# A change to a kernel

A Trainium2 kernel in raw Bass. Each change is traced through the code before it is run; then its result is given, and at the end why.

## The inputs

From the reference program:

~~~python
D_MODEL = 1024
BATCH = 1
SEQ = 256
DEPTH = 2
GRID_W = 64
CTX_LEN = 256
ROPE_THETA = 10000.0
NORM_EPS = 1e-6
SUBLN_EPS = 1e-5
LN_EPS = 1e-5
Q_BLOCK = 128
A_GROUPS = 8
A_WIDTH = D_MODEL // 2
A_GROUP_DIM = A_WIDTH // A_GROUPS
A_CHUNK = 128
B_HEADS = 4
B_HEAD_DIM = 64
B_V_DIM = 2 * B_HEAD_DIM
B_WIDTH = B_HEADS * B_V_DIM
B_QK = B_HEADS * 2 * B_HEAD_DIM
EVEN_IN = 3 * A_WIDTH + 2 * B_QK + 2 * B_WIDTH
EVEN_MIX = A_WIDTH + B_WIDTH
EVEN_SPLITS = (A_WIDTH, 2 * A_WIDTH, 3 * A_WIDTH, 3 * A_WIDTH + B_QK,
               3 * A_WIDTH + 2 * B_QK, 3 * A_WIDTH + 2 * B_QK + B_WIDTH)
C_HEADS = 8
C_NOPE = 128
C_ROPE = 64
C_V = 128
C_Q_RANK = 256
C_KV_RANK = 128
C_WIDTH = C_HEADS * C_V
ODD_IN = C_Q_RANK + C_KV_RANK + C_ROPE + C_WIDTH
ODD_SPLITS = (C_Q_RANK, C_Q_RANK + C_KV_RANK, C_Q_RANK + C_KV_RANK + C_ROPE)
N_EVEN = (DEPTH + 1) // 2
N_ODD = DEPTH // 2
F32 = jnp.float32
HEAD_DIM = 64
HEADS_A = 8
HEADS_B = 8
HEADS_C = 8
WIDTH = HEADS_A * HEAD_DIM
def setup_inputs(seed=0):
    out = dict(first_inputs(seed))
    for name, value in second_inputs(seed + 1).items():
        if name != "x":
            out[name + "_2"] = value
    return out
def setup_inputs(seed=0):
    import zlib
    import numpy as np
    out = dict(_drawn_inputs(seed))
    spreads = {}
    factors = {'norm_w': 8.0,
     'ada_b': 5.768,
     'a_bs': 8.0,
     'a_ln_w': 8.0,
     'a_ln_b': 8.0,
     'b_lq1': 8.0,
     'b_lk1': 4.053,
     'b_lq2': 189.136,
     'b_lk2': 8.0,
     'b_subln_w': 8.0,
     'c_q_norm_w': 8.0,
     'c_wq_b': 2.697,
     'c_kv_norm_w': 8.0,
     'final_w': 2.702,
     'norm_gain_2': 4.118,
     'forget_bias_2': 2.866}
    for name, (base, spread) in spreads.items():
        noise = np.random.default_rng([zlib.crc32(name.encode()), seed]).standard_normal(out[name].shape)
        drawn = base * np.exp(spread * noise) if base else spread * noise
        out[name] = __import__('jax').numpy.asarray(drawn.astype(out[name].dtype))
    for name, factor in factors.items():
        out[name] = (out[name] * factor).astype(out[name].dtype)
    return out
~~~

## The kernel

This version passes the check below. Parts that the changes do not touch are left out, as marked.

~~~python
from contextlib import ExitStack
import numpy as np
import concourse.bass as bass
import concourse.mybir as mybir
F32 = mybir.dt.float32
F32R = mybir.dt.float32r
I32 = mybir.dt.int32
ALU = mybir.AluOpType
ACT = mybir.ActivationFunctionType
AX_X = mybir.AxisListType.X
P = 128
D = 1024
KT = D // P
SEQ = 256
TOK = 512
LAT, CTX = slice(0, SEQ), slice(SEQ, TOK)
NORMED, EARLY = (LAT, CTX), (CTX, LAT)
# ... lines 18 to 28 left out
HEADS, HEAD_DIM, WIDTH = 8, 64, 512
IDX0 = 12 * WIDTH
MISC0 = IDX0 + 512
N_FEW = 8 + 8
N_SMALL = 64 + N_FEW
# ... lines 34 to 43 left out
K_AXC, K_AXS, K_PRC, K_PRS, K_ID, K_MASK, K_CUM, K_END = 0, 256, 512, 768, 1024, 1152, 1408, 1664
# ... lines 45 to 95 left out
    last = {"av": "act", "au": "act", "bv": "act", "bq": "act", "bk": "act", "az": "dve", "bz": "dve", "eout": "dve",
            "ckv": "act", "kr": "act", "cq": "act", "cz": "dve", "oout": "dve",
            "qi": "act", "q": "act", "k": "act", "g": "dve", "out": "dve"}
# ... lines 99 to 121 left out
ADA_COLS = 256
ADA_FIRST, ADA_ALL, NADA_RAW = 8, 24, 4
# ... lines 124 to 240 left out
TB, NT2 = len(TR1), len(TR2)
# ... lines 242 to 245 left out
assert NT2 % 2 == 0 and len(TR1_OF) == TB and len(TR2_OF) == NT2
assert L1_PAIR[L1_IN - 1] == NPAIR1 - 1
def weight_source(t, name, i, layer=None):
# ... lines 249 to 278 left out
    if name == "misc":
        return cols(w, MISC0, N_SMALL)
# ... lines 281 to 298 left out
def build_program(nc, t, out):
    with ExitStack() as ctx:
        def sb(name, shape, dt=F32):
            return ctx.enter_context(nc.sbuf_tensor(name, shape, dt))
        def ps(name, shape):
            return ctx.enter_context(nc.psum_tensor(name, shape, F32))
        def sem(name):
            return ctx.enter_context(nc.semaphore(name))
        with nc.sbuf_tensor("ada_raw", [P, NADA_RAW, KT, ADA_COLS], F32) as ada_raw, \
# ... lines 308 to 314 stand in the diff
        w_hi, w_lo = sb("w_hi", [P, NSPLIT, WEL], F32R), sb("w_lo", [P, NSPLIT, WEL], F32R)
        work = sb("work", [P, 12288])
        const = sb("const", [P, K_END])
        ones = sb("ones", [P, P])
        vec = sb("vec", [P, V_END])
        mod = sb("mod", [P, 2, NADA, 2])
        amod = sb("amod", [P, 2, 2, KT])
        cond = sb("cond", [P, KT, 2])
        pick2 = sb("pick2", [P, 2])
        scr = sb("scr", [P, 2, TOK])
        tanh = sb("tanh", [P, 2, TOK])
        expd = sb("expd", [P, 2, TOK])
        prob = sb("prob", [P, 2, TOK])
        prob_t = sb("prob_t", [P, 2, TOK])
        rope = sb("rope", [P, 2, SEQ])
        terms2 = sb("terms2", [P, 2, SEQ])
        shuf, cosx = terms2[:, 0, :], terms2[:, 1, :]
        ntmp = sb("ntmp", [P, 4, SEQ])
        rs_v = ntmp[:, 0:2, :].rearrange("p a n -> p (a n)")
        rs_t = terms2[:, :, :].rearrange("p a n -> p (a n)")
        rs = sb("rs", [P, TOK])
        col = sb("col", [P, 4, 4])
        gain2_0 = sb("gain2_0", [P, KT])
        small = sb("small", [P, 64])
        lamt = tanh[:, 0, 0:4 * B_HEAD_DIM].rearrange("p (j d) -> p j d", j=4)
        lnst = sb("lnst", [P, 4, 8])
        eps_rms, eps_ln = sb("eps_rms", [P, 1]), sb("eps_ln", [P, 1])
        ident = const[:, K_ID:K_ID + P]
        mask = const[:, K_MASK:K_MASK + SEQ]
        cum = const[:, K_CUM:K_CUM + SEQ]
# ... lines 345 to 363 left out
        mix_o = [w[:, 0:C_HEADS * SEQ].rearrange("p (h n) -> p h n", h=C_HEADS) for w in (m_hi, m_lo)]
        ckv_o, cq_o = expd[:, 0, :], expd[:, 1, :].rearrange("p (k n) -> p k n", k=2)
        kvn_hi, kvn_lo = m_hi[:, 2048:2560], m_lo[:, 2048:2560]
        cqn_hi = m_hi[:, 2560:3072].rearrange("p (k n) -> p k n", k=2)
        cqn_lo = m_lo[:, 2560:3072].rearrange("p (k n) -> p k n", k=2)
# ... lines 369 to 380 left out
        lf_rows = work[:, 11264:11264 + 2 * N_DECAY].rearrange("p (i c) -> p i c", i=2)
        decay_rest = work[:, 11648:11904]
        wf = work[:, 11904:11936].rearrange("p (i c) -> p i c", i=2)
        lf = work[:, 11936:11952].rearrange("p (i c) -> p i c", i=2)
        lfa = work[:, 11952:11968].rearrange("p (i c) -> p i c", i=2)
        top8 = work[:, 12000:12016]
# ... lines 387 to 393 stand in the diff
        fbias = sb("fbias", [P, LAYERS_2, HEADS])
# ... lines 395 to 403 stand in the diff
        landed = [sem(f"landed{i}") for i in range(NRAW)]
        x_in = [sem(f"x_in{n}") for n in range(4)]
        vec_in, ident_in, const_in, ws_in, ln_in, lam_in, misc_in, stored = (
            sem("vec_in"), sem("ident_in"), sem("const_in"), sem("ws_in"), sem("ln_in"), sem("lam_in"),
            sem("misc_in"), sem("stored"))
        ones_set, eps_set, lam_set = sem("ones_set"), sem("eps_set"), sem("lam_set")
        lam_exp = sem("lam_exp")
        cond_t, cond_set, cond_zero = sem("cond_t"), sem("cond_set"), sem("cond_zero")
        ada_in = [[sem(f"ada_in{half}{j}") for j in range(NADA_RAW)] for half in range(2)]
# ... lines 413 to 417 left out
        tr_done, tr_free = sem("tr_done"), sem("tr_free")
# ... lines 419 to 424 left out
        act_step, dve_step = sem("act_step"), sem("dve_step")
# ... lines 426 to 439 left out
        ctx_bank = [sc[:, 1, 0:SEQ], tr[:, 0, 0:SEQ], tr[:, 1, 0:SEQ]]
        ctx_sums, ctx_rows = ac[:, 2:4], sc[:, 1, CTX]
        q_sums, kv_sums = ac[:, 8:10], ac[:, 16:20]
        q_stat, kv_stat = lnst[:, 0:3, 0:2], lnst[:, 0:3, 4:8]
        misc_hi, misc_lo, misc_mm, misc_set = sem("misc_hi"), sem("misc_lo"), sem("misc_mm"), sem("misc_set")
# ... lines 445 to 453 left out
        last_mean, last_root = sem("last_mean"), sem("last_root")
        block = ctx.enter_context(nc.Block())
        def bank(g):
            return pj[:, g % NBANK, :]
        def layer_gain(lay, k):
            c = V_GAIN2 + KT * lay + k
# ... lines 460 to 467 stand in the diff
            use = TB + lay * NT2 + TR2_OF[("mt", (half, n))]
            tiles = (slice(None), slice(4 * half, 4 * half + 4), token_tile(EARLY[lay], n))
            return use, tr[:, use % 2, :].rearrange("p (m q) -> p m q", m=4), h_hi[tiles], h_lo[tiles]
        def y_bank(i, half):
            return (tr, sc)[half][:, i, :]
# ... lines 473 to 492 left out
        def ada_bank(n):
            if n >= ADA_FIRST:
                return bank(G1_OF[("ada", n)]), bank(G1_OF[("adat", n)])
            place = (sc[:, 1, :], ac[:, :])[n % 2]
# ... lines 497 to 530 left out
        def split_pieces(r):
            name, n = chunk_at(r), flat_len(r)
            src, (hi, lo) = raw[:, r % NRAW, :], split_slot(r)
            if name == "kr":
                twice = src[:, 0:n].rearrange("p (k a m) -> p k a m", k=KT, a=1).broadcast_to([P, KT, 2, C_ROPE])
# ... lines 536 to 549 left out
        def _(sp):
            sp.dma_start(const[:, K_ID:K_ID + P], t["consts"][:, K_ID:K_ID + P]).then_inc(ident_in, 16)
# ... lines 552 to 560 left out
            def load_ada(n):
                if n >= NADA_RAW:
                    sp.wait_ge(*sums_ready(n - NADA_RAW))
                q = ADA_QUANTUM[n]
                c0 = ADA_COLS * (q % 12)
                src = t["ada_w"][q // 12].rearrange("(k p) m -> p k m", p=P)[:, :, c0:c0 + ADA_COLS]
                for half in range(2):
                    tiles = slice(4 * half, 4 * half + 4)
                    sp.dma_start(ada_raw[:, n % NADA_RAW, tiles, :], src[:, tiles, :])\
                        .then_inc(ada_in[half][n % NADA_RAW], 16)
# ... lines 571 to 578 left out
            for r in range(3, RB + LAYERS_2 * C2):
# ... lines 580 to 582 left out
                if r == 6:
                    for a, b in ((0, K_ID), (K_ID + P, K_END)):
                        sp.dma_start(const[:, a:b], t["consts"][:, a:b]).then_inc(const_in, 16)
                    for j, name in enumerate(("b_lq1", "b_lk1", "b_lq2", "b_lk2")):
                        sp.dma_start(lamt[:, j, :], t[name].broadcast_to([P, B_HEAD_DIM])).then_inc(lam_in, 16)
                    for lay in range(LAYERS_2):
                        sp.dma_start(fbias[:, lay, :], t["forget_bias_2"][lay:lay + 1].broadcast_to([P, HEADS]))\
                            .then_inc(lam_in, 16)
                    sp.dma_start(lnw, t["a_ln_w"].broadcast_to([P, A_WIDTH])).then_inc(ln_in, 16)
                    sp.dma_start(lnb, t["a_ln_b"].broadcast_to([P, A_WIDTH])).then_inc(ln_in, 16)
                    by_half = t["a_bs"][0].rearrange("(m e) q -> e m q", e=2)
                    for e in range(2):
                        sp.dma_start(bias_s.rearrange("p (m q) -> p m q", m=4)[64 * e:64 * e + 64],
                                     by_half[e:e + 1].broadcast_to([64, 4, P])).then_inc(ln_in, 16)
# ... lines 597 to 603 left out
        def _(pool):
            pool.memset(cond32[:], 0.0).then_inc(cond_zero, 1)
# ... lines 606 to 608 left out
            pool.wait_ge(tr_done, TB)
            pool.dma_start(misc_raw, weight_source(t, "misc", 0, 0)).then_inc(misc_in, 16)
            for lay in range(1, LAYERS_2):
                pool.wait_ge(misc_lo, lay)
                pool.dma_start(misc_raw, weight_source(t, "misc", 0, lay)).then_inc(misc_in, 16)
        @block.scalar
        def _(act):
# ... lines 616 to 620 left out
            def split_hi(r):
# ... lines 622 to 626 left out
                for src, hi, _ in split_pieces(r):
                    last = nc.scalar.activation(hi, src, ACT.Copy)
# ... lines 629 to 633 left out
            def norm_hi(u, k, cols, shift):
                act.wait_ge(n_tmp, u + 1)
                if shift is None:
                    nc.scalar.activation(h_hi[:, k, cols], ntmp[:, u % 4, :], ACT.Copy).then_inc(n_hi, 1)
                else:
                    nc.scalar.activation(h_hi[:, k, cols], ntmp[:, u % 4, :], ACT.Identity,
                                         bias=shift).then_inc(n_hi, 1)
            def turned(use, dst, src):
                act.wait_ge(tr_done, use + 1)
                nc.scalar.activation(dst, src, ACT.Copy).then_inc(tr_free, 1)
            def early_h_hi(lay, k):
                if k == 0 and lay == 0:
                    act.wait_ge(gain_set, 1)
                nc.scalar.activation(h_hi[:, k, EARLY[lay]], x_t[:, k, LAT], ACT.Copy, scale=layer_gain(lay, k))\
                    .then_inc(early_hi, 1)
            def misc_split_hi(lay):
                act.wait_ge(misc_in, 16 * (lay + 1))
                for src, hi, _ in misc_split:
                    last = nc.scalar.activation(hi, src, ACT.Copy)
                last.then_inc(misc_hi, 1)
            def ada_evacuate(n):
# ... lines 655 to 658 left out
                nc.scalar.activation(ada_rows[:, n % 2, :], ada_bank(n)[0][:, 0:ADA_COLS], ACT.Copy).then_inc(signal, 1)
# ... lines 660 to 668 left out
            act.wait_ge(tr_free, 1)
# ... lines 670 to 696 left out
            def l0_turned(use):
# ... lines 698 to 711 left out
                else:
# ... lines 713 to 716 left out
                    nc.scalar.activation(expd[:, i % 2, :], src, ACT.Copy, scale=subln).then_inc(tr_free, 1)
            def rope_input(i, dst_scale, src):
                if i >= 2:
                    act.wait_ge(rope_out, i - 1)
                nc.scalar.activation(rope[:, i % 2, :], src, ACT.Copy, scale=dst_scale).then_inc(rope_in, 1)
            def l0_evacuate(c):
# ... lines 723 to 730 left out
                elif kind == "bv":
                    nc.scalar.activation(scr[:, i % 2, :], src, ACT.Copy).then_inc(freed["act"], 1)
                elif kind in ("bq", "bk"):
# ... lines 734 to 737 left out
                    nc.scalar.activation(dst[:, i, CTX], src[:, CTX], ACT.Copy, scale=scale).then_inc(freed["act"], 1)
# ... lines 739 to 753 left out
            def product_hi(i):
                n = MIX_ORDER.index(i)
                act.wait_ge(pr_set, n + 1)
                nc.scalar.activation(m_hi[:, TOK * i:TOK * i + TOK], prod_e[:, n % NMIX, :], ACT.Copy).then_inc(m_hi_set, 1)
            n_turn = TR1_OF[("av", 0)]
            for s in range(L0_IN + L0_DRAIN):
# ... lines 760 to 762 left out
                for u in L0_UNITS.get(s - 2, []):
                    act.wait_ge(pv_done, slot_units(L0_UNITS, u)[-1] + 1)
                    nc.scalar.activation(o_e[:, u // 4, P * (u % 4):P * (u % 4) + P], ac[:, P * (u % 4):P * (u % 4) + P],
                                         ACT.Copy).then_inc(o_set, 1)
# ... lines 767 to 801 left out
            for m in range(KT + 1):
                if m >= 1:
                    cols = slice(0, TOK) if m <= HALVED else LAT
# ... lines 805 to 826 left out
            def l1_turned(use):
                kind, i = TR1[use]
                src = tr[:, use % 2, :]
                act.wait_ge(pv_done, 16 + i // 2)
                turned(use, prob_t[:, i % 2, :], src)
            def l1_evacuate(c):
                for kind, i, engine in chunk_groups(*L1_CHUNKS[c]):
# ... lines 834 to 838 left out
                    if kind == "ckv":
                        act.wait_ge(lat_mm, 1)
                        nc.scalar.activation(scr[:, 0, :], src, ACT.Square).then_inc(lat_sq, 1)
                        nc.scalar.activation(ckv_o, src, ACT.Copy).then_inc(freed["act"], 1)
                    elif kind == "cq":
                        nc.scalar.activation(scr[:, i, 0:SEQ], src[:, 0:SEQ], ACT.Square).then_inc(lat_sq, 1)
                        nc.scalar.activation(cq_o[:, i, :], src[:, 0:SEQ], ACT.Copy).then_inc(freed["act"], 1)
                    elif kind == "kr":
                        rope_input(8, 1.0, src[:, LAT])
                        nc.scalar.activation(kr_o[:, CTX], src[:, CTX], ACT.Copy).then_inc(freed["act"], 1)
# ... lines 849 to 852 left out
                    elif kind == "kn":
                        nc.scalar.activation(kn_o[:, i, :], src, ACT.Copy).then_inc(freed["act"], 1)
                    elif kind == "qn":
                        nc.scalar.activation(qn_o[:, i, :], src[:, 0:SEQ], ACT.Copy, scale=MLA_SCALE).then_inc(freed["act"], 1)
                    elif kind == "qr":
                        j = 9 + i
                        act.wait_ge(rope_out, j - 1)
                        nc.scalar.activation(rope[:, j % 2, :], src[:, 0:SEQ], ACT.Copy, scale=MLA_SCALE)\
                            .then_inc(freed["act"], 1)
            for s in range(L1_IN + L1_DRAIN):
                if 1 <= s < L1_FREE:
                    split_hi(C0 + s + AHEAD)
                while n_turn < TB and TURNS1[n_turn][0] == s - 1 and TR1[n_turn][0] not in PROBS:
# ... lines 866 to 868 left out
                if p is not None:
                    heads, q = slice(p // 2 * 2, p // 2 * 2 + 2), slice(P * (p % 2), P * (p % 2) + P)
                    act.wait_ge(pr_set, 8 + p + 1)
                    nc.scalar.activation(mix_o[0][:, heads, q], prod_o[:, :, q], ACT.Copy).then_inc(m_hi_set, 1)
                if 1 <= s <= L1_IN:
                    l1_evacuate(s - 1)
                if s == LAT_SLOT + 1:
                    act.wait_ge(lat_tmp, 3)
                    nc.scalar.activation(kvn_hi, ntmp[:, 0:2, :].rearrange("p a n -> p (a n)"), ACT.Copy).then_inc(lat_hi, 1)
                if s in L1_NORM:
                    l1_norm_hi(max(KT, L1_NORM[s][0] - 1), L1_NORM[s][1] - 1)
                if s == LAT_SLOT:
                    act.wait_ge(lat_tmp, 2)
                    nc.scalar.activation(cqn_hi, ntmp[:, 2:4, :], ACT.Copy).then_inc(lat_hi, 1)
                if s == L1_IN:
                    split_hi(C0 + s + AHEAD)
                while n_turn < TB and TURNS1[n_turn][0] == s and TR1[n_turn][0] in PROBS:
# ... lines 886 to 908 left out
            for lay in range(LAYERS_2):
                def h_evacuate(c):
                    for kind, i, _ in chunk_groups(*B2_CHUNKS[c]):
# ... lines 912 to 916 left out
                        if kind == "qi":
                            nc.scalar.activation(qi_h[:, i, :], src, ACT.Copy).then_inc(freed["act"], 1)
                        elif kind in ("q", "k"):
                            scale = QK_SCALE if kind == "q" else 1.0
                            if BRANCH_ORDER[i // 4] == FORGET:
                                dst = q_h if kind == "q" else k_h
                                nc.scalar.activation(dst[:, i % NQK, :], src, ACT.Copy, scale=scale).then_inc(freed["act"], 1)
                            else:
                                h_rope_input(rope_free(i), kind == "k", scale, src)
                        elif kind == "v":
# ... lines 927 to 929 left out
                            nc.scalar.activation(v_h[:, n, :], bank(g), ACT.Copy).then_inc(freed["act"], 1)
# ... lines 931 to 943 left out
                def h_rope_input(n, place, scale, src):
                    act.wait_ge(rope_out, ROPES1 + lay * ROPES2 + n)
                    nc.scalar.activation(rope[:, int(place), :], src, ACT.Copy, scale=scale).then_inc(freed["act"], 1)
                def h_turned(use):
                    kind, i = TR2[use]
                    at = TB + lay * NT2 + use
                    src = tr[:, (TB + use) % 2, :]
                    if kind == "misc":
                        turned(at, wf, src[:, 0:2 * N_FEW].rearrange("p (i c) -> p i c", i=2))
                    elif kind == "cf":
                        turned(at, decay_rest[0:N_DECAY, :], src[0:N_DECAY, 0:SEQ])
                    elif kind == "mt":
                        _, tiles, hi, _ = merge_turned(lay, *i)
                        act.wait_ge(tr_done, at + 1)
                        nc.scalar.activation(hi, tiles, ACT.Copy, scale=0.5).then_inc(tr_free, 1)
                    else:
                        if i >= 2:
# ... lines 961 to 970 stand in the diff
                        h_turned(n_turn2)
                        n_turn2 += 1
                    t = PAIR_SLOT.get(s - 3)
                    if t is not None:
                        act.wait_ge(pv2_done, lay * NTRIP + t + 1)
                        nc.scalar.activation(o_h[:, t, :], ac[:, SEQ * (t % 2):SEQ * (t % 2) + SEQ], ACT.Copy).then_inc(o2_set, 1)
                    if s >= 2 and s - 2 < C2 and s <= B2_IN + 1 and B2_CHUNKS[s - 2][0] == "g":
                        i = B2_CHUNKS[s - 2][1]
                        act.wait_ge(og_set, lay * NTRIP + i + 1)
                        nc.scalar.activation(g_hi[:, i, :], ntmp[:, 2 * (i % 2) + 1, :], ACT.Copy).then_inc(g_hi_set, 1)
# ... lines 981 to 1003 left out
                    if t is not None:
                        for u in (2 * t, 2 * t + 1):
                            if u >= 2:
                                act.wait_ge(tr_done, TB + lay * NT2 + TR2_OF[("p", u - 2)] + 1)
# ... lines 1008 to 1013 left out
                        for u in (2 * t, 2 * t + 1):
                            act.wait_ge(recip_set, lay * 24 + u + 1)
                            for i, (a, b) in enumerate(((0, 128), (128, 384))):
                                j = 16 + 2 * (u % 4) + i
                                nc.scalar.activation(expd[:, u % 2, a:b], expd[:, u % 2, a:b], ACT.Copy, scale=small[:, j:j + 1])\
                                    .then_inc(prob2_set, 1)
                for m in range(KT + 1):
                    if 1 <= m < KT:
                        split_hi(pos(B2_IN + m, lay) + AHEAD)
                    if m >= 1:
# ... lines 1024 to 1029 left out
                        if lay == LAYERS_2 - 1:
                            nc.scalar.activation(y_cm[:, m - 1, :], x_t[:, m - 1, LAT], ACT.Copy,
# ... lines 1032 to 1036 left out
            for i in range(2):
                nc.scalar.activation(y_tok[:, i, 512:1024], y_bank(i, 1), ACT.Copy, scale=col[:, 2, i:i + 1]).then_inc(y_act, 1)
# ... lines 1039 to 1041 left out
        def _(dve):
# ... lines 1043 to 1103 left out
            def norm_lo(u, k, cols, shift):
                dve.wait_ge(n_hi, u + 1)
                hi = h_hi[:, k, cols].bitcast(F32)
                if shift is None:
                    nc.vector.tensor_tensor(h_lo[:, k, cols], ntmp[:, u % 4, :], hi, ALU.subtract).then_inc(n_lo, 1)
                else:
                    nc.vector.scalar_tensor_tensor(h_lo[:, k, cols], ntmp[:, u % 4, :], shift, hi, ALU.add,
# ... lines 1111 to 1119 left out
            def rotate_two(src, dst, cos, sin, shuffle):
                dve.wait_ge(rope_out, rotations[0])
                rotations[0] += 1
                cos2, sin2 = (table.rearrange("p (a n) -> p a n", a=1).broadcast_to([P, 2, SEQ]) for table in (cos, sin))
# ... lines 1124 to 1127 left out
            ax_cos, ax_sin = const[:, K_AXC:K_AXC + SEQ], const[:, K_AXS:K_AXS + SEQ]
            pr_cos, pr_sin = const[:, K_PRC:K_PRC + SEQ], const[:, K_PRS:K_PRS + SEQ]
            def early_h_lo(lay, k):
                dve.wait_ge(early_hi, lay * KT + k + 1)
                nc.vector.scalar_tensor_tensor(h_lo[:, k, EARLY[lay]], x_t[:, k, LAT], layer_gain(lay, k),
                                               h_hi[:, k, EARLY[lay]].bitcast(F32), ALU.mult, ALU.subtract).then_inc(early_lo, 1)
            def misc_split_lo(lay):
                dve.wait_ge(misc_hi, lay + 1)
                for src, hi, lo in misc_split:
# ... lines 1137 to 1146 left out
            nc.vector.tensor_scalar(cond32[:, :, 0:2], cond[:], 0.5, None, ALU.mult).then_inc(cond_set, 1)
            def ada_finish(n):
# ... lines 1149 to 1152 left out
                bias = vec[:, col:col + 2].rearrange("p (e a) -> p e a", a=1).broadcast_to([P, 2, 2])
# ... lines 1154 to 1233 left out
            def head_rsqrt(j):
                dve.wait_ge(tr_free, TR1_OF[("hs", j)] + 1)
# ... lines 1236 to 1241 left out
            def head_end(h):
                dve.wait_ge(tr_free, TR1_OF[("hr", h)] + 1)
                dve.wait_ge(hs_gated, h + 1)
                nc.vector.tensor_tensor(product_place(4 + h), o_e[:, h, :], expd[:, h % 2, :], ALU.mult).then_inc(pr_set, 1)
            for s in range(L0_IN + L0_DRAIN):
# ... lines 1247 to 1265 left out
                if s == LN_STAT:
                    dve.wait_ge(tr_free, TR1_OF[("av", 3)] + 1)
# ... lines 1268 to 1363 left out
            def l1_evacuate(c):
                for kind, i, _ in chunk_groups(*L1_CHUNKS[c]):
# ... lines 1366 to 1369 left out
                    elif kind == "qr":
                        dve.wait_ge(*freed_at(g, None))
                        rotate(rope[:, (9 + i) % 2, :], qr_o[:, i, :], ax_cos, ax_sin, AX_SHUFFLE)
# ... lines 1373 to 1383 left out
            for s in range(L1_IN + L1_DRAIN):
# ... lines 1385 to 1410 left out
                if p is not None:
                    heads, q = slice(p // 2 * 2, p // 2 * 2 + 2), slice(P * (p % 2), P * (p % 2) + P)
# ... lines 1413 to 1427 left out
                if p is not None:
                    heads, q = slice(p // 2 * 2, p // 2 * 2 + 2), slice(P * (p % 2), P * (p % 2) + P)
                    dve.wait_ge(pv_done, 16 + p + 1)
                    nc.vector.scalar_tensor_tensor(
                        prod_o[:, :, q], ac[:, SEQ * (p % 2):SEQ * (p % 2) + SEQ].rearrange("p (e n) -> p e n", e=2), 0.5,
# ... lines 1433 to 1465 left out
            for lay in range(LAYERS_2):
                masks = (mask[:, P:SEQ], mask)
                def h_evacuate(c):
                    for kind, i, _ in chunk_groups(*B2_CHUNKS[c]):
                        g = G2_OF[(kind, i)]
                        if kind == "k" and BRANCH_ORDER[i // 4] != FORGET:
                            dve.wait_ge(*freed_at(g, lay))
                            rotate_two(rope[:, :, :], qk_h[:, i % NQK, :, :], pr_cos, pr_sin, PR_SHUFFLE)
# ... lines 1474 to 1536 left out
                factor = slice(0, SEQ) if lay else slice(SEQ, TOK)
# ... lines 1538 to 1547 left out
                for s in range(B2_IN + B2_DRAIN):
# ... lines 1549 to 1553 left out
                    if s == 1:
                        h_norm(1, 3)
                    if s == 2:
                        h_norm(3, 6)
                    if s == 3:
                        h_norm(6, KT + 1)
# ... lines 1560 to 1566 stand in the diff
                        i = 2 * QI_SLOT[s]
                        dve.wait_ge(*freed_at(G2_OF[("qi", i + 1)], lay))
                        rotate_two(qi_h[:, i:i + 2, :], qi_h[:, i:i + 2, :], pr_cos, pr_sin, PR_SHUFFLE)
                    if lay == 0 and s in X_SLOT:
                        k = X_SLOT[s]
                        dve.wait_ge(x_set, 1)
# ... lines 1573 to 1579 left out
                    if s - 1 in MERGE_TURN:
                        for n in range(2):
                            use, tiles, hi, lo = merge_turned(lay, MERGE_TURN[s - 1], n)
                            dve.wait_ge(tr_free, use + 1)
# ... lines 1584 to 1596 left out
                    if s == FEW_SLOT:
                        dve.wait_ge(tr_free, TB + lay * NT2 + TR2_OF[("misc", 0)] + 1)
# ... lines 1599 to 1616 left out
                    if s == DECAY_SLOT + 1:
                        dve.wait_ge(tr_free, TB + lay * NT2 + TR2_OF[("cf", 0)] + 1)
# ... lines 1619 to 1656 left out
        def _(pe):
            def turn_bank(use):
                if use >= 2:
                    pe.wait_ge(tr_free, use - 1)
            def products(dst, term, first, final):
                lh, ll, rh, rl = term
                nc.tensor.matmul(dst, lh, rh, start=first, stop=False)
                nc.tensor.matmul(dst, lh, rl, start=False, stop=False)
                return nc.tensor.matmul(dst, ll, rh, start=False, stop=final)
            def chunk_terms(kind, i, c, lay):
                wh, wl = split_views(pos(c, lay))
                kt = wh.shape[1]
                if kind in ("av", "au", "bv", "bq", "bk", "az", "bz", "ckv", "kr"):
                    return [(wh[:, k, :], wl[:, k, :], h_hi[:, k, :], h_lo[:, k, :]) for k in range(kt)], TOK
                if kind in ("cq", "cz"):
                    return [(wh[:, k, :], wl[:, k, :], h_hi[:, k, LAT], h_lo[:, k, LAT]) for k in range(kt)], SEQ
                if kind in ("q", "k", "g"):
                    return [(wh[:, k, :], wl[:, k, :], h_hi[:, k, NORMED[lay]], h_lo[:, k, NORMED[lay]]) for k in range(kt)], SEQ
                if kind == "eout":
                    return [(wh[:, k, :], wl[:, k, :], m_hi[:, TOK * k:TOK * k + TOK], m_lo[:, TOK * k:TOK * k + TOK])
                            for k in range(kt)], TOK
                if kind == "oout":
                    return [(wh[:, k, :], wl[:, k, :], m_hi[:, SEQ * k:SEQ * k + SEQ], m_lo[:, SEQ * k:SEQ * k + SEQ])
                            for k in range(kt)], SEQ
                if kind == "kn":
                    a = slice(P * (i % 4), P * (i % 4) + P)
                    return [(wh[:, 0, a], wl[:, 0, a], kvn_hi, kvn_lo)], TOK
                if kind == "vm":
                    a = slice(P * i[1], P * i[1] + P)
                    return [(kvn_hi[:, a], kvn_lo[:, a], wh[:, 0, TOK:2 * TOK], wl[:, 0, TOK:2 * TOK])], TOK
                if kind == "qn":
                    a = slice(P * (i % 2), P * (i % 2) + P)
                    return [(wh[:, k, a], wl[:, k, a], cqn_hi[:, k, :], cqn_lo[:, k, :]) for k in range(kt)], SEQ
                if kind == "qr":
                    a = slice(2 * P, 3 * P)
                    return [(wh[:, k, a], wl[:, k, a], cqn_hi[:, k, :], cqn_lo[:, k, :]) for k in range(kt)], SEQ
                return [(wh[:, k, :], wl[:, k, :], h_hi[:, k, EARLY[lay]], h_lo[:, k, EARLY[lay]]) for k in range(kt)], SEQ
            def project(c, lay=None, part=(0.0, 1.0), moving=None, order=range(KT)):
# ... lines 1695 to 1698 left out
                for kind, i, _ in chunk_groups(*chunks[c]):
                    g = of[(kind, i)]
                    terms, n = chunk_terms(kind, i, c, lay)
                    kt = len(terms)
# ... lines 1703 to 1705 left out
                    for n_k in range(k0, k1):
                        k = order[n_k]
                        if moving is not None:
                            pe.wait_ge(moving[0], moving[1](k))
                        last = products(bank(g)[:, 0:n], terms[k], n_k == 0, n_k == kt - 1)
                    if k1 == kt:
                        last.then_inc(proj_done, 1)
            def project_tokens(c, lay):
# ... lines 1714 to 1720 left out
                for n in range(2):
# ... lines 1722 to 1724 left out
                    for e in range(2):
# ... lines 1726 to 1728 left out
                        else:
                            tok = token_tile(NORMED[lay], n)
                            rows = h_hi[:, k, tok], h_lo[:, k, tok]
                        last = products(bank(g), (*rows, wh[:, e, :], wl[:, e, :]), k == 0, k == kt - 1)
# ... lines 1733 to 1736 left out
            def condition(n):
# ... lines 1738 to 1742 left out
                for half in range(2):
                    pe.wait_ge(ada_in[half][n % NADA_RAW], 16 * (n // NADA_RAW + 1))
                    for c in range(4):
                        last = nc.tensor.matmul(sums[32 * c:32 * c + 32, 0:ADA_COLS], cond32[:, 4 * half + c, :],
                                                ada_raw[:, n % NADA_RAW, 4 * half + c, :], start=half == 0, stop=half == 1)
# ... lines 1748 to 1774 left out
            nc.tensor.transpose(tr[:, 0, 0:V_END], vec_rows[0:V_END, :], const[0:V_END, K_ID:K_ID + V_END]).then_inc(tr_done, 1)
# ... lines 1776 to 1828 left out
            def l0_values(u):
                h, i = u // 4, u % 4
                tiles = range(4) if i < 2 else range(2, 4)
                pe.wait_ge(tr_free, TR1_OF[("p", u)] + 1)
# ... lines 1833 to 1856 left out
            for s in range(L0_IN + L0_DRAIN):
                units = L0_UNITS.get(s, [])
                if s in (MIX_SLOT, MIX_SLOT + 1):
                    if s == MIX_SLOT:
                        pe.wait_ge(ln_set, 4)
                        pe.wait_ge(tr_free, TR1_OF[("ws", 1)] + 1)
# ... lines 1863 to 1904 left out
                if s == WS_SLOT:
                    pe.wait_ge(ws_in, 16)
                    for i in range(2):
                        use = TR1_OF[("ws", i)]
                        turn_bank(use)
                        for j in range(4):
                            last = nc.tensor.transpose(tr[:, use % 2, P * j:P * j + P], ws_raw[:, 4 * i + j, :], ident)
                        last.then_inc(tr_done, 1)
            early, ready = 7 / KT, (m_lo_set, lambda k: MIX_ORDER.index(k) + 1)
            for m, part in ((0, (0.0, early)), (1, (0.0, early)), (0, (early, 1.0)), (1, (early, 1.0))):
                project(L0_IN + m, part=part, moving=ready, order=MIX_ORDER)
            for m in range(2, HALVED):
                project(L0_IN + m, order=MIX_ORDER)
            def half_project(m, cols, dst):
                wh, wl = split_views(pos(L0_IN + m, None))
                for n, k in enumerate(MIX_ORDER):
                    a = slice(TOK * k + cols.start, TOK * k + cols.stop)
                    last = products(dst, (wh[:, k, :], wl[:, k, :], m_hi[:, a], m_lo[:, a]), n == 0, n == KT - 1)
# ... lines 1923 to 1928 left out
            pe.wait_ge(tr_free, TR1_OF[("p1", 0)])
# ... lines 1930 to 1941 left out
            def l1_scores(p):
                hp, q = p // 2, slice(P * (p % 2), P * (p % 2) + P)
# ... lines 1944 to 1950 left out
                for e in range(2):
                    rows = slice(64 * e, 64 * e + 64)
                    last = nc.tensor.matmul(sc[:, e, :], qr_o[rows, hp, q], kr_o[rows, :], start=False, stop=True)
                last.then_inc(sc_done, 1)
            def l1_values(p):
                pe.wait_ge(tr_free, TR1_OF[("p1", 2 * p + 1)] + 1)
# ... lines 1957 to 1959 left out
                for e in range(2):
                    h, c0 = p // 2 * 2 + e, SEQ * (p % 2) + P * e
                    for n in range(4):
                        last = nc.tensor.matmul(ac[:, c0:c0 + P], v_o[:, n, P * h:P * h + P], prob_t[:, e, P * n:P * n + P],
# ... lines 1964 to 1968 left out
            def latent_spread(dst, stat, nt, value):
                pe.wait_ge(lat_col, value)
                for i in range(nt):
                    last = nc.tensor.matmul(dst[:, P * i:P * i + P], stat[:, 2, i:i + 1].broadcast_to([P, P]), ident,
                                            start=True, stop=True)
                last.then_inc(lat_rs, 1)
            def out_part(tiles, a, b):
                for m in tiles:
                    project(C0 + L1_IN + m, part=(a / KT, b / KT), moving=(m_lo_set, lambda k: 8 + k // 2 * 2 + 2))
            for s in range(L1_IN):
# ... lines 1979 to 1982 left out
                if s < L1_IN:
# ... lines 1984 to 1991 left out
                    if s == 0:
                        for k in range(KT):
                            for c in range(2):
                                project(C0 + c, moving=(n_lo, lambda j: 2 * KT + j + 1), part=(k / KT, (k + 1) / KT))
# ... lines 1996 to 2014 left out
                    elif s == 3:
                        project(C0 + s, part=(0.0, 0.75))
                        pe.wait_ge(ctx_col, 1)
                        for i in range(2):
                            last = nc.tensor.matmul(ctx_rows[:, P * i:P * i + P], col[:, 2, 2 + i:3 + i].broadcast_to([P, P]),
# ... lines 2020 to 2022 left out
                    elif s >= 2:
                        project(C0 + s, moving=ready)
# ... lines 2025 to 2042 left out
            for lay in range(LAYERS_2):
                def turn2_bank(use):
                    if use >= 2:
                        pe.wait_ge(tr_free, TB + lay * NT2 + use - 1)
                    return tr[:, (TB + use) % 2, :]
                HALVES = (slice(0, 64), slice(64, 128))
                def index_scores(m):
                    pe.wait_ge(rope_out, ROPES1 + lay * ROPES2 + ROPE_ORDER.index(("qi", m // 2)) + 1)
                    pe.wait_ge(neg_set, lay * 48 + 4 * (m + 1))
                    for e, rows in enumerate(HALVES):
                        nc.tensor.matmul(sc[:, e, 0:128], qi_h[rows, m, 0:P], ki_h[rows, 0:P], start=True, stop=True)
                    for e, rows in enumerate(HALVES):
                        last = nc.tensor.matmul(sc[:, e, 128:384], qi_h[rows, m, P:SEQ], ki_h[rows, :], start=True, stop=True)
                    last.then_inc(is_done, 1)
                def pair_scores(pair):
# ... lines 2058 to 2072 left out
                    if forget:
                        for e in range(2):
                            head = 2 * (pair % 4) + e
                            one = pick[0:N_DECAY, head:head + 1].broadcast_to([N_DECAY, P])
# ... lines 2077 to 2079 left out
                def pair_values(pair):
                    pe.wait_ge(tr_free, TB + lay * NT2 + TR2_OF[("p", 2 * pair + 1)] + 1)
# ... lines 2082 to 2084 left out
                        pe.wait_ge(o2_set, lay * NTRIP + pair)
                    c0, v = SEQ * (pair % 2), v_h[:, :, P * (pair % 4):P * (pair % 4) + P]
                    for e, rows in enumerate(HALVES):
                        nc.tensor.matmul(ac[rows, c0:c0 + SEQ], v[:, 0, rows], prob_t[:, e, 0:SEQ], start=True, stop=False)
                    for e, rows in enumerate(HALVES):
                        last = nc.tensor.matmul(ac[rows, c0 + P:c0 + SEQ], v[:, 1, rows], prob_t[:, e, SEQ:384],
# ... lines 2091 to 2109 stand in the diff
                    use = TR2_OF[("mt", (half, n))]
                    bank_t = turn2_bank(use)
                    if half:
                        pe.wait_ge(mg_lo, lay * 4 + n + 1)
                    pe.wait_ge(mg_set, lay * 4 + 2 * half + n + 1)
                    for m in range(4):
                        last = nc.tensor.transpose(bank_t[:, P * m:P * m + P], acc_h[:, n, P * m:P * m + P], ident)
                    last.then_inc(tr_done, 1)
                for s in range(B2_IN):
# ... lines 2119 to 2125 left out
                    ready = None
                    if (kind, i) == ("q", 0):
                        ready = (n_lo, lambda k: 4 * KT + lay * KT + k + 1)
                    if kind in ("v", "merge", "branch"):
                        project_tokens(s, lay)
                    else:
# ... lines 2132 to 2141 stand in the diff
                        pe.wait_ge(lf_set, lay + 1)
                        nc.tensor.matmul(bank_t[0:N_DECAY, 0:SEQ], lf_rows[:, 0, :], cum[:, 0:SEQ], start=True, stop=False)
                        nc.tensor.matmul(bank_t[0:N_DECAY, P:SEQ], lf_rows[:, 1, :], cum[:, 0:P], start=False, stop=True)\
                            .then_inc(tr_done, 1)
                    if s - 1 in PAIR_SLOT:
                        for v in (2 * PAIR_SLOT[s - 1], 2 * PAIR_SLOT[s - 1] + 1):
# ... lines 2148 to 2157 left out
                def turn_output(k):
                    pe.wait_ge(y_gain, k + 1)
                    if k == 0:
                        pe.wait_ge(tr_free, TB + LAYERS_2 * NT2)
# ... lines 2162 to 2167 left out
                project(B2_IN, lay, part=(0.0, 0.5), moving=merged)
# ... lines 2169 to 2172 left out
                project(B2_IN, lay, part=(0.5, 1.0), moving=merged)
# ... lines 2174 to 2206 left out
~~~

## The check

Each version is built for the chip and then run in the instruction-level simulator with its race detector on. The run must end, and the outputs must be finite and agree with the reference within bounds. A version can fail by a data race, a semaphore race, a deadlock, NaN or inf, wrong values, a read of memory that it has not written, or a refusal by the build. The simulator fills memory that was never written with NaN and refuses most reads of bytes that still belong to an earlier tile. The race detector takes semaphore waits and drains, with what follows from them, as order. Queue order serves between TensorE's matmuls and transposes, except in the row-tile case below; on another engine it does not order a compute instruction's write after an earlier compute instruction's read, whatever the distance. It also counts as data races, when nothing orders them, two engines on one PSUM bank and 32-partition quadrant, reads included; two matmuls from different row tiles of one tiling mode into one bank and quadrant; and two Pool instructions in which different Q7 cores both read or both write the same 16 partitions, the cores being counted from each operand's start partition. A wait on an engine's compute instruction covers its earlier compute instructions. Most reads of SBUF or PSUM bytes last written under another tensor's name are refused, padding included.

## Change 1, to the kernel above

~~~diff
--- before.py
+++ after.py
@@ -308,7 +308,6 @@
                 nc.sbuf_tensor("cond32", [P, KT, 32], F32) as cond32:
             pass
         m_hi, m_lo = sb("m_hi", [P, KT * TOK], F32R), sb("m_lo", [P, KT * TOK], F32R)
-        few_parts = [sb("few_hi", [P, KT, N_FEW], F32R), sb("few_lo", [P, KT, N_FEW], F32R)]
         x_t = sb("x_t", [P, KT, TOK])
         h_hi, h_lo = sb("h_hi", [P, KT, TOK], F32R), sb("h_lo", [P, KT, TOK], F32R)
         raw = sb("raw", [P, NRAW, WEL])
@@ -387,7 +386,8 @@
         vec_rows = scr[:, 0, 0:P]
         relu = tanh[:, :, 0:384]
         ada_rows = tanh[:, 1, :].rearrange("p (a n) -> p a n", a=2)
-        misc_sb = rope[0:N_FEW, 1, :]
+        few_rows = slice(HEAD_DIM, N_SMALL)
+        misc_sb = rope[few_rows, 1, :]
         qi_h, ki_h = x_t[:, 0:4, CTX], x_t[:, 4, CTX]
         g_hi = m_hi[:, 0:NTRIP * SEQ].rearrange("p (t n) -> p t n", t=NTRIP)
         g_lo = m_lo[:, 0:NTRIP * SEQ].rearrange("p (t n) -> p t n", t=NTRIP)
@@ -395,9 +395,8 @@
         pick = sb("pick", [P, HEADS], F32R)
         decays = [h_hi[:, 0, EARLY[lay]] for lay in range(LAYERS_2)]
         misc_raw = prob[:, :, :].rearrange("p a (k m) -> p (a k) m", m=P)[:, :, 0:N_SMALL]
-        key_parts = [w[:, 3072:4096].rearrange("p (k a m) -> p k a m", k=KT, a=2) for w in (m_hi, m_lo)]
-        misc_split = [(misc_raw[:, :, 0:HEAD_DIM].rearrange("p k (a m) -> p k a m", a=1).broadcast_to([P, KT, 2, HEAD_DIM]),
-                       *key_parts), (misc_raw[:, :, HEAD_DIM:N_SMALL], few_parts[0][:], few_parts[1][:])]
+        misc_parts = [w[:, 3072:3072 + KT * N_SMALL].rearrange("p (k m) -> p k m", k=KT) for w in (m_hi, m_lo)]
+        misc_split = [(misc_raw, *misc_parts)]
         y_tok = work[:, 0:2048].rearrange("p (i c) -> p i c", i=2)
         y_cm = work[:, 2048:4096].rearrange("p (k n) -> p k n", k=KT)
         pj, sc, tr, ac = ps("pj", [P, NBANK, 512]), ps("sc", [P, 2, 512]), ps("tr", [P, 2, 512]), ps("ac", [P, 512])
@@ -460,8 +459,6 @@
             return vec[:, c:c + 1] if lay else gain2_0[:, k:k + 1]
         def square_sums(s, nt):
             return sc[:, 1, 0:nt] if s in (2, 3) else ac[:, 0:nt]
-        def few_bank(lay):
-            return tr[0:N_FEW, (TB + lay * NT2 + 1) % 2, 0:SEQ]
         def token_tile(cols, n):
             return slice(cols.start + P * n, cols.start + P * n + P)
         def merge_turned(lay, half, n):
@@ -961,10 +958,11 @@
                             act.wait_ge(pv2_done, lay * NTRIP + i // 2)
                         turned(at, prob_t[:, i % 2, 0:384], src[:, 0:384])
                 split_hi(pos(0, lay) + AHEAD)
-                act.wait_ge(misc_mm, 2 * lay + 2)
-                nc.scalar.activation(ki_h, ac[:, 0:SEQ], ACT.Copy).then_inc(misc_set, 1)
+                act.wait_ge(misc_mm, lay + 1)
                 act.wait_ge(rope_out, ROPES1 + lay * ROPES2)
-                nc.scalar.activation(misc_sb, few_bank(lay), ACT.Copy).then_inc(misc_set, 1)
+                nc.scalar.activation(misc_sb, ac[few_rows, 0:SEQ], ACT.Copy).then_inc(misc_set, 1)
+                nc.scalar.activation(ki_h[0:HEAD_DIM, :], ac[0:HEAD_DIM, 0:SEQ], ACT.Copy)
+                nc.scalar.activation(ki_h[HEAD_DIM:P, :], ac[0:HEAD_DIM, 0:SEQ], ACT.Copy).then_inc(misc_set, 1)
                 n_turn2 = 0
                 for s in range(B2_IN + B2_DRAIN):
                     while n_turn2 < NT2 and TURNS2[n_turn2][0] == s - 1:
@@ -1560,7 +1558,7 @@
                         if lay == 0:
                             nc.vector.tensor_scalar(rs[:, 0:SEQ], sc[:, 0, 0:SEQ], 1.0, None, ALU.mult).then_inc(x_set, 1)
                     if s == KI_SLOT:
-                        dve.wait_ge(misc_set, 2 * lay + 1)
+                        dve.wait_ge(misc_set, 2 * lay + 2)
                         after(nc.vector.tensor_tensor(ki_h, ki_h, sc[:, 0, factor], ALU.mult))
                         rotate(ki_h, ki_h, pr_cos, pr_sin, PR_SHUFFLE)
                     if s in QI_SLOT:
@@ -2091,19 +2089,12 @@
                                                 start=False, stop=True)
                     last.then_inc(pv2_done, 1)
                 pe.wait_ge(misc_lo, lay + 1)
-                key_hi, key_lo = (w[:, 3072:4096].rearrange("p (k m) -> p k m", k=KT) for w in (m_hi, m_lo))
-                few_hi, few_lo = few_parts
-                moving = [(h_hi[:, k, EARLY[lay]], h_lo[:, k, EARLY[lay]]) for k in range(KT)]
-                terms = [(key_hi[:, k, :], key_lo[:, k, :], *moving[k]) for k in range(KT)]
-                few = [(few_hi[:, k, :], few_lo[:, k, :], *moving[k]) for k in range(KT)]
+                small_hi, small_lo = misc_parts
+                terms = [(small_hi[:, k, :], small_lo[:, k, :], h_hi[:, k, EARLY[lay]], h_lo[:, k, EARLY[lay]])
+                         for k in range(KT)]
                 for k in range(KT):
                     pe.wait_ge(early_lo, lay * KT + k + 1)
-                    last = products(ac[:, 0:SEQ], terms[k], k == 0, k == KT - 1)
-                    if k == KT - 1:
-                        last.then_inc(misc_mm, 1)
-                    if k == 0:
-                        pe.wait_ge(tr_free, TB + lay * NT2)
-                    last = products(few_bank(lay), few[k], k == 0, k == KT - 1)
+                    last = products(ac[0:N_SMALL, 0:SEQ], terms[k], k == 0, k == KT - 1)
                 last.then_inc(misc_mm, 1)
                 sum_squares(2 + lay, 2 if lay else 4)
                 def turn_merged(half, n):
@@ -2132,10 +2123,11 @@
                         project(s, lay, moving=ready)
                     if s == 0:
                         bank_t = turn2_bank(TR2_OF[("misc", 0)])
-                        pe.wait_ge(misc_set, 2 * lay + 2)
+                        pe.wait_ge(tr_free, TB + lay * NT2)
+                        pe.wait_ge(misc_set, 2 * lay + 1)
                         for i in range(2):
                             last = nc.tensor.transpose(bank_t[:, N_FEW * i:N_FEW * i + N_FEW], misc_sb[:, P * i:P * i + P],
-                                                       const[0:N_FEW, K_ID:K_ID + N_FEW])
+                                                       const[few_rows, K_ID + HEAD_DIM:K_ID + N_SMALL])
                         last.then_inc(tr_done, 1)
                     if s == DECAY_SLOT:
                         bank_t = turn2_bank(TR2_OF[("cf", 0)])
~~~

### Trace

1. The hunks, in order.
   - `few_parts` (two F32R tensors) is removed.
   - `few_rows = slice(64, 80)` is new, and `misc_sb` becomes `rope[64:80, 1, :]`.
   - `key_parts` and `few_parts` become `misc_parts`, views of `m_hi`/`m_lo` columns 3072 to 3711. `misc_split` has one entry.
   - `few_bank` (a `tr` bank) is removed.
   - ACT waits `misc_mm` at `lay + 1`. It writes `misc_sb` from `ac[64:80]` first, then `ki_h` in two halves from `ac[0:64]`.
   - DVE's wait at `KI_SLOT` becomes `2 * lay + 2`.
   - PE runs one chain of 8 products into `ac[0:80, 0:256]`, with one `misc_mm` increment. Its `tr_free` wait is dropped there.
   - At `s == 0` PE gains the `tr_free` wait and waits `misc_set` at `2 * lay + 1`. The transposes use `const[64:80, K_ID+64:K_ID+80]`.

2. Do the shapes agree? `N_FEW` is 16 and `N_SMALL` is 80, so `m_hi[:, 3072:3712]` viewed as (8, 80) fits the 4096 columns. `misc_raw` is `[P, 8, 80]`, the shape of each part. The range lies inside the old 3072:4096 and above `g_hi`; `kvn` and `cqn` end at 3072. ACT's loop makes one pass and increments `misc_hi` once. The body of `misc_split_lo` is partly left out; its printed header unpacks three items, as the new entry supplies.

3. Who writes the matmul operands before their read? ACT fills the hi part and DVE the lo part; PE holds `pe.wait_ge(misc_lo, lay + 1)` before the first product. For lay 1 the parts are rewritten, and the dedicated few buffers no longer exist. The key parts already occupied these bytes under the same signals. The printed lines do not show where `misc_split_hi(1)` is called, but every byte now rewritten was also rewritten there before.

4. Is the chain legal and complete? The stationary operand is `[128, 80]`, the moving one `[128, 256]`, and the output 80 partitions by 1 KiB of one bank. k = 0 has `start=True`, k = 7 has `stop=True`, and `products` adds three matmuls each. By the Trainium skill's PSUM page, the opening matmul clears the bank over the quadrants written, here 0 to 95. Stale rows 80 to 95 are never read, since ACT reads 0:64 and 64:80. The following `sum_squares(2 + lay, ...)` goes to `sc[:, 1, ...]`, so no second group opens in `ac`.

5. Semaphore counts. `misc_mm` rises once per layer: ACT waits 1, then 2. `misc_set` rises twice per layer: lay 0 gives 1 at `misc_sb` and 2 at the second `ki_h` half; lay 1 gives 3 and 4. PE waits 1 and 3; DVE waits 2 and 4. All increments of each come from one engine. DVE's wait on the last half also covers the first half, earlier on ACT.

6. Does removing the `tr_free` wait expose `tr`? The chain no longer writes `tr`. At `s == 0` the transposes go to `turn2_bank(TR2_OF[("misc", 0)])`. The new `pe.wait_ge(tr_free, TB + lay * NT2)` says ACT has evacuated every earlier turn, so either bank is free of ACT's reads whichever parity applies. A later second turn also inherits that, since PE has already waited. `few_bank` no longer occupies the other bank, so no evacuation of it is owed.

7. Did the dropped wait also guard something between its old and new place? Between lie the rest of the chain, `sum_squares` and `project(0)`. The write to `ac` at k = 0 already preceded the old wait. As for `sc[:, 1]`, PE reached here after output projections. In lay 0, `moving=(m_lo_set, ...)` follows the values, which waited for `tr_free` of each pair's probabilities, and those follow the reads of the scores. In lay 1, `project(B2_IN, ..., moving=merged)` closes the previous layer; `merged` itself is left out. No printed access depended on the old position.

8. PE's wait on `misc_set` is weaker: 2·lay+1 covers the `misc_sb` copy but not the two `ki_h` reads of `ac[0:64]`. Can PE write `ac` while ACT still reads it? During `s == 0` it writes a `tr` bank, and `index_scores` writes `sc`. The next printed writer is `pair_values(0)`, at `ac[rows, 0:256]`. It first executes `pe.wait_ge(tr_free, TB + lay * NT2 + TR2_OF[("p", 1)] + 1)`. That value needs ACT's `turned(at, prob_t...)`, issued after both `ki_h` copies on ACT; a wait on an engine's compute instruction covers its earlier compute instructions. The bank is therefore free, and the overlap question closes there.

9. Are the ACT operands legal? `ac[64:80]` to `rope[64:80]` is a start at 64 with 16 partitions. The second half reads partitions 0 to 63 and writes 64 to 127: source and destination starts differ. Both ranges start on quadrant boundaries and take partitions from dim 0. The Trainium skill does not say that a ScalarE input and output must start at the same partition; its Vector page judges input and output start quadrants separately, though that is another engine. Both halves hold the same 64 rows, as the old duplicated weight columns gave.

10. Are the transposes right? The input is 16 partitions from 64, and the identity block rows 64:80, columns 64:80, is a 16-square identity starting on the same partition. The output `[128, 16]` lands at columns 0 and 16, which `turned(at, wf, src[:, 0:32])` reads. `const[:, K_ID:K_ID + P]` was loaded over all partitions. Both transposes sit on the same row tile at 64, and earlier users of the bank were evacuated before the wait, so two row tiles do not meet in one bank.

11. Is `rope[64:80, 1]` free when written? ACT still waits `rope_out` at `ROPES1 + lay * ROPES2` first. PE reads after `misc_set`. Later `h_rope_input` writes `rope[:, 1, :]`, whose rows 0:16 were owed the same protection before; the exact slots are left out.

12. Could the moved waits make a cycle? ACT now waits `rope_out` before `ki_h`, but that count comes from rotations of earlier layers, and DVE's `KI_SLOT` wait in this layer is not needed for it. PE's `tr_free` count likewise comes only from earlier turns. PE's chain needs `early_lo`, unchanged.

13. Is `ki_h` overwritten too early? It is `x_t[:, 4, CTX]`; in lay 1 the last old readers are PE's `index_scores`, which precede the chain whose `misc_mm` ACT awaits. In ACT's own order the writes come later than before, not earlier.

14. Weighing: no fault is followed to a failure. The riskiest new access is the pair of `ki_h` reads of `ac` beyond PE's weakened wait, closed by the `tr_free` wait in `pair_values`; next is the 0-to-64 partition shift. A pass is forecast, with some doubt left for unseen readers of `misc_mm` or `misc_set`.

Verdict before the run: it passes the check (chance of passing: 86 in 100).

### Result

The version failed with a data race.

~~~text
RaceCondition: Single-core race (core 0)
WRITE(x_t) without proper synchronization with prior op WRITE(cond32) which is DVE instruction #11, but this WRITE is only synchronized with DVE instructions through #0.
Prior Instruction I-3308 : DVE TensorScalarPtr wait:S[dve_step]>=2 out=[dt.float32@cond32_set:[[256, 128], [32, 8], [1, 2]]] in=[dt.float32@cond_set:[[16, 128], [1, 16]], 0.5] op0=AluOpType.mult reverse0=False op1=AluOpType.bypass reverse1=False apply_transpose=False is_tensor_scalar_addr=False is_scalar_tensor_tensor=False is_tensor_tensor_scan=False negate_second_output=False  update:S[cond_set]++1
Current Instruction I-677 : ACT Activation wait:S[tr_done]>=2 out=[dt.float32@x_t_set:[[4096, 128], [1, 512]]] in=[dt.float32@tr_set+512:[[1024, 128], [1, 512]], 0, 1, 0] func=ActivationFunctionType.Copy  update:S[tr_free]++1
~~~

## Trying a fix

The message pairs ACT's I-677, a Copy from `tr` into the first 512 columns of `x_t`, with DVE's I-3308, the 0.5 scaling into `cond32`. They share bytes. `ada_raw` takes 4*8*256*4 = 32768 bytes per partition and `cond32` 8*32*4 = 1024; both leave the allocator at `pass`. `m_hi` and `m_lo` refill 2*16384 = 32768 bytes, and the removed `few_parts` filled 2*512 = 1024, exactly `cond32`. Deleting `few_parts` therefore moves `x_t` onto `cond32`, while `condition` still reads it and early token turns fill `x_t`. A repair has to keep `x_t` off those bytes. A wait would tie the turns to the conditioning work; giving `cond32` its own kernel-long place costs the 1024 bytes that `few_parts` held. `ada_raw` still shares only with `m_hi` and `m_lo`, as before.

~~~diff
--- before.py
+++ after.py
@@ -305,8 +305,8 @@
         def sem(name):
             return ctx.enter_context(nc.semaphore(name))
-        with nc.sbuf_tensor("ada_raw", [P, NADA_RAW, KT, ADA_COLS], F32) as ada_raw, \
-                nc.sbuf_tensor("cond32", [P, KT, 32], F32) as cond32:
+        with nc.sbuf_tensor("ada_raw", [P, NADA_RAW, KT, ADA_COLS], F32) as ada_raw:
             pass
         m_hi, m_lo = sb("m_hi", [P, KT * TOK], F32R), sb("m_lo", [P, KT * TOK], F32R)
+        cond32 = sb("cond32", [P, KT, 32])
         x_t = sb("x_t", [P, KT, TOK])
         h_hi, h_lo = sb("h_hi", [P, KT, TOK], F32R), sb("h_lo", [P, KT, TOK], F32R)
~~~

`cond32` keeps bytes 32768 to 33791 past the start of `ada_raw` and no longer shares them; `x_t` and everything after it return to their earlier places. The space total equals that of the passing kernel, and no count changes. The remaining risk is a second fault that the early race hid: the copy of `ki_h` from partitions 0 to 64, the weaker `misc_set` wait, the moved `tr_free` wait, or an unseen use of the changed counts. A pass is more likely than not. Chance of passing: 85 in 100.

The patched version passed the check.

The run confirms that giving `cond32` its own place removes the race, and that none of the risks in the forecast fails the check; the patched version was not run on a chip. The patch cures the fault with no added order. It gives up the 1024 bytes per partition that deleting `few_parts` freed, while the single chain and the single `misc_split` entry stay. A wait on `cond_set` before the turns into `x_t` would order the two writes of the message, but any `condition` matmul that runs after those turns would then read token data. The message reports only the two writes. How the calls of `condition` lie against the turns is in left-out lines, so that `condition` still reads the bytes then is inferred, not shown.

## Why change 1 failed

The rule is in the message: two engines' writes to the same bytes need an order. Before the change the few buffers lay there, written only by the misc split, whose load follows `pool.wait_ge(tr_done, TB)`.

A chip would likely be harmed (not run): the engines are unsynchronized, and either the token data in `x_t` or the stationary operand that `condition` reads can be overwritten.

The trace in hindsight. No step visited the allocation. Step 1 lists "`few_parts` (two F32R tensors) is removed", and step 3 notes that "the dedicated few buffers no longer exist", but only asks who writes the new operands. The effect of the deletion on the tensors allocated after it was not examined.

The printed lines gave what was needed: the `with` block closed by `pass`, the order of the allocations after it, and shapes whose sizes match pair for pair, which suggests a deliberate overlay. The early `pool.memset(cond32[:], 0.0)` and the `condition` matmuls show that `cond32` is in use.

Step 14's forecast of a pass therefore fails, with its 86: that no fault had been followed was true of the trace, but only because the byte offsets were never added. The risk it ranked first, the `ki_h` reads beyond the weakened `misc_set` wait, is in the patched version too and passed there, as did the 0-to-64 partition shift; that settles neither for a chip.

To carry over. When a change adds, deletes, resizes or moves an SBUF tensor allocated after a scoped block that has closed, re-add the byte offsets and check which later tensor now lies on the block's still-live buffers.
